# A change to a kernel

A Trainium2 kernel in raw Bass. Each change is traced through the code before it is run; then its result is given, and at the end why.

## The inputs

From the reference program:

~~~python
D_MODEL = 1024
BATCH = 1
SEQ = 1024
DEPTH = 2
DEC_BATCH = 8
DEC_SEQ = 4
PAST_LEN = 8192
PAGE_SIZE = 128
MIX_W = D_MODEL
N_MIXERS = 4
BRANCH_W = MIX_W // N_MIXERS
S5_CH = 16
S5_GROUPS = BRANCH_W // S5_CH
S5_STATE = 64
HGRN_HEADS = 4
HGRN_DK = 64
HGRN_DV = BRANCH_W // HGRN_HEADS
MLSTM_HEADS = 4
MLSTM_DH = BRANCH_W // MLSTM_HEADS
RET_HEADS = 4
RET_DK = 32
RET_DV = BRANCH_W // RET_HEADS
ROPE_BASE = 10000.0
CHUNK = 64
EPS = 1e-6
LOGI_PAD = -1e30
PROJ_SIZES = (
    BRANCH_W, BRANCH_W,
    HGRN_HEADS * HGRN_DK, HGRN_HEADS * HGRN_DK, BRANCH_W, BRANCH_W,
    BRANCH_W, BRANCH_W, BRANCH_W, BRANCH_W, MLSTM_HEADS, MLSTM_HEADS, BRANCH_W,
    RET_HEADS * RET_DK, RET_HEADS * RET_DK, BRANCH_W, BRANCH_W,
)
D_IN = sum(PROJ_SIZES)
kernel_name = 'hymba_style_s5_hgrn2_mlstm_retnet_step'
~~~

The reference program's inputs, by name, type and shape:

~~~text
x_prompt: float32 [1, 1024, 1024]
x_sample: float32 [8, 4, 1024]
state_s5_re: float32 [2, 8, 16, 64]
state_s5_im: float32 [2, 8, 16, 64]
state_hgrn: float32 [2, 8, 4, 64, 64]
state_mlstm_C: float32 [2, 8, 4, 64, 64]
state_mlstm_n: float32 [2, 8, 4, 64]
state_mlstm_m: float32 [2, 8, 4]
state_ret: float32 [2, 8, 4, 32, 64]
norm_w: float32 [2, 1024]
w_in: float32 [2, 1024, 3592]
w_out: float32 [2, 1024, 1024]
final_norm_w: float32 [1024]
s5_lambda_re: float32 [2, 16, 64]
s5_lambda_im: float32 [2, 16, 64]
s5_B_re: float32 [2, 16, 64, 16]
s5_B_im: float32 [2, 16, 64, 16]
s5_C_re: float32 [2, 16, 16, 64]
s5_C_im: float32 [2, 16, 16, 64]
s5_D: float32 [2, 256]
s5_log_dt: float32 [2, 16]
s5_w_glu: float32 [2, 256, 256]
hgrn_lb_logits: float32 [2, 256]
mlstm_b_i: float32 [2, 4]
mlstm_b_f: float32 [2, 4]
~~~

## The kernel

This version passes the check below. Parts that the changes do not touch are left out, as marked.

~~~python
from contextlib import ExitStack
import numpy as np
import concourse.bass as bass
from concourse import mybir
F32 = mybir.dt.float32
F32R = mybir.dt.float32r
U8 = mybir.dt.uint8
ALU = mybir.AluOpType
ACT = mybir.ActivationFunctionType
AX = mybir.AxisListType.X
P = 128
D = 1024
KT = D // P
SEQ, DEPTH, NB, DSEQ = 1024, 2, 8, 4
PAST = 8192
HALF = SEQ // 2
TS = NB * DSEQ
W = HALF + TS
WP = HALF + P
CH = 128
NCH = HALF // CH
WC = 264
D_IN = 3592
EPS = 1e-6
BLOCKS = [
# ... lines 26 to 33 left out
BLOCK = {b[0]: b for b in BLOCKS}
class Signal:
    def __init__(self, nc, ctx, name, keys, unit=1):
        self.sem = ctx.enter_context(nc.semaphore(name))
        self.name, self.unit, self.fired, self.keys = name, unit, set(), list(keys)
        self.value = {k: unit * (i + 1) for i, k in enumerate(self.keys)}
    def inc(self, key):
        assert key in self.value and key not in self.fired, (self.name, key)
        self.fired.add(key)
        return self.sem, self.unit
    def at(self, key):
        return self.sem, self.value[key]
class Chain:
    def __init__(self, nc, ctx, name):
        self.sem, self.n = ctx.enter_context(nc.semaphore(name)), 0
    def inc(self):
        self.n += 1
        return self.sem, 1
    def now(self):
        return self.sem, self.n
class Bank:
    def __init__(self, nc, ctx, name, uses, tensor):
        self.t = tensor
        self.full = Signal(nc, ctx, name + "_full", uses)
        self.free = Signal(nc, ctx, name + "_free", uses)
    def claim(self, pe, key):
        i = self.full.keys.index(key)
        if i:
            pe.wait_ge(*self.free.at(self.full.keys[i - 1]))
def pieces_of_block(n, name):
    odd = n % 2
    kinds = ([(j, m) for j in range(2) for m in range(1 + odd)] if BLOCK[name][3] == "ch"
             else [(t,) for t in range(NCH + odd)])
    return [(n, name) + k for k in kinds]
def weave(a, b):
    def groups(steps):
        out = []
        for x in steps:
            if out and (x[1] in ("A0", "A1", "P", "N", "u", "store") or x[1] is None or isinstance(x[1], tuple) and x[1][0] == "take"):
                out[-1].append(x)
            else:
                out.append([x])
        return out
# ... lines 77 to 88 left out
    def project(n, br, after=None):
        out, late = [], []
        for b in BLOCKS:
            if b[0][:2] == br and br in parts:
                ks = pieces_of_block(n, b[0])
                for k in ks:
                    out += [(("proj", n, b[0]), ("mm", k))] + late
                    late = [(("proj", n, b[0]), ("take", k))]
                late += (after or {}).get(b[0], [])
        return out + late
# ... lines 99 to 121 left out
    def norm(n):
        return [(("norm", n), t) for t in range(NCH + n % 2)]
    def outs(n):
        return [(("out", n), (n, b, t)) for b in range(4) for t in range(NCH + n % 2)]
    def s5set(l):
        return [(("s5set", l), x) for x in ("c", "v", "w", "s")] if "s5" in parts else []
    def s5(n, stages):
        return [(("s5", n), x) for x in stages] if "s5" in parts else []
# ... lines 130 to 150 left out
LEVELS = [64, 32, 16, 8, 4, 2, 1]
NL = len(LEVELS)
SLEV = [2, 1]
DLEV = [16, 8, 4, 2, 1]
DB = 32
CONST = {}
# ... lines 157 to 177 left out
    at, cols = 0, []
    for k, a in parts.items():
        a = np.asarray(a, np.float32)
        full = np.zeros((P, a.shape[1]), np.float32)
# ... lines 182 to 203 left out
def trunk_kernel(nc, inp, out, parts=("hg", "ml", "rt", "s5")):
    plan = make_plan(parts)
    ctx = ExitStack()
    with ctx:
        def sb(name, shape, dt=F32):
            return ctx.enter_context(nc.sbuf_tensor(name, shape, dt))
        def signal(name, keys, unit=1):
            return Signal(nc, ctx, name, keys, unit)
        def tiles_of(n):
            return range(NCH + n % 2)
        def chunk_len(c):
            return CH if c < NCH else TS
        def cols(c):
            return slice(c * CH, c * CH + chunk_len(c))
        def outs_of(n):
            return [(n, b, t) for b in range(4) for t in tiles_of(n)]
# ... lines 220 to 228 left out
        for s, part in plan:
# ... lines 230 to 246 left out
        def decayed_q(c):
            return ex.rearrange("p (a x) -> p a x", a=2) if c < NCH else hq2[:, :, 2 * HALF:2 * W]
        def mix_rows(br, n):
            if br == "hg" and n % 2:
                return [8, 9]
            return {"s5": [0, 1], "hg": [2, 3], "ml": [4, 5], "rt": [6, 7]}[br]
        def mix_order(n):
            return [k for br in ("s5", "hg", "ml", "rt") for k in mix_rows(br, n)]
        score_keys, upd_keys, aux_keys = [], [], []
        for s, part in plan:
# ... lines 257 to 285 left out
        psum = ctx.enter_context(nc.psum_tensor("psum", [P, 8, 512], F32))
        PB = [Bank(nc, ctx, f"proj{i}", [k for k in proj_uses if bank_of[k] == i], psum[:, i, :]) for i in range(3)]
        scores = Bank(nc, ctx, "scores", score_keys, psum[:, 3:5, :])
        outb = Bank(nc, ctx, "outb", mixes, psum[:, 5, :])
        aux = Bank(nc, ctx, "aux", aux_keys, psum[:, 6, :])
        upd = Bank(nc, ctx, "upd", upd_keys, psum[:, 7, :])
        const = sb("const", [P, inp["c_packed"].shape[1]])
        cm = sb("cm", [P, inp["c_masks"].shape[1]], U8)
        def C(name):
            at, rows, width = CONST[name]
            return const[0:rows, at:at + width]
        ident = C("ident")
# ... lines 298 to 311 left out
        ST = sb("ST", [P, 4, CH])
# ... lines 313 to 322 left out
        QE = sb("QE", [P, NL, 2, CH])
# ... lines 324 to 331 left out
            def __init__(self, name, size):
                self.t, self.at, self.size, self.name = sb(name, [P, size]), 0, size, name
            def take(self, *shape, rows=P):
                n = int(np.prod(shape))
                v = self.t[0:rows, self.at:self.at + n]
                self.at += n
                assert self.at <= self.size, (self.name, self.at)
                if len(shape) > 1:
                    names = "abcd"[:len(shape)]
                    v = v.rearrange(f"p ({' '.join(names)}) -> p {' '.join(names)}", **dict(zip(names[1:], shape[1:])))
                return v
        R1, R2 = Carve("r1", 8480), Carve("r2", 10200)
        cm_wide = R1.take(inp["c_masks"].shape[1])
        R1.at = 0
        hq, hk, hcum = R1.take(2 * W), R1.take(2 * W), R1.take(2 * W)
        hv, hgate = R1.take(5, 256), R1.take(5, 256)
        at = R1.at
        E = R1.take(10, 2 * CH)
        R1.at = at
        hf, hu = R1.take(2 * W), R1.take(2 * W)
        R1.at = 0
        rq, rk = R1.take(4, W), R1.take(W)
        rv, rgate = R1.take(5, 256), R1.take(5, 256)
        at = R1.at
        rtab, rtmp = R1.take(4, W), R1.take(2, HALF)
        R1.at = at
# ... lines 358 to 362 left out
        G_, SP_, M_, WK_, A_ = range(5)
        R2.at = 0
# ... lines 365 to 367 left out
        at = R2.at
        ct = [R2.take(8 * 9 * 16) for _ in range(2)]
        R2.at = at
        cWT = R2.take(8, 2, P)
        cK = cW.rearrange("p r q s c -> p (r q s c)")[0:16, :].rearrange("p (g x) -> p g x", g=16)
        R2.at = 0
        ux, U = R2.take(2, W), R2.take(16, 72)
        sG = R2.take(2, 8, 64)
        at = R2.at
        sX, sE = R2.take(2, 8, 65), R2.take(2, 8, 64)
        R2.at = at
        yT = R2.take(2, W)
        R2.at = at + 8 * 65 * 2 + 1024
        sMx = R2.take(16 * P)
        sWT, sT = sMx.rearrange("p (q r x) -> p q r x", q=8, r=2), sMx.rearrange("p (g x) -> p g x", g=16)
        at = R2.at
        sV = R2.take(2, 8, P)
        R2.at = at
        stmp = [R2.take(8, 64) for _ in range(2)]
        R2.at = at
        yg = R2.take(2, W)
        R2.at = at + 2048
        wglu = R2.take(2, 256)
        sX0 = R2.take(2, 8, NB)
        sXf = R2.take(2, 8, NB)
        Yall = sG.rearrange("p r q b -> p (r q b)")
        Ys = sb("Ys", [64, 16, NB])
        gt = U.rearrange("p g b -> p (g b)")[:, 0:2 * W].rearrange("p (j w) -> p j w", j=2)
        s5c = sb("s5c", [P, DEPTH, 3, 8])
        s5v = sb("s5v", [P, 26, 16])
        s5i = sb("s5i", [P, 16], mybir.dt.int32)
        s5x = sb("s5x", [P, 2, 8])
        s5d = sb("s5d", [P, DEPTH, 2])
        s5p = sb("s5p", [P, 2, 16, 9])
        Tm = nc.dram_tensor("Tm", (DEPTH, 16, P, P), F32, kind="Internal").ap()
        WTm = nc.dram_tensor("WTm", (DEPTH, P, 16 * P), F32, kind="Internal").ap()
        VTm = nc.dram_tensor("VTm", (DEPTH, P, 2, 8, P), F32, kind="Internal").ap()
        Em = nc.dram_tensor("Em", (DEPTH, P, 1024), F32, kind="Internal").ap()
        ud = nc.dram_tensor("ud", (256, W), F32, kind="Internal").ap()
        yd = nc.dram_tensor("yd", (256, W), F32, kind="Internal").ap()
        gate_of = {"hg": hgate, "rt": rgate, "ml": mgate}
        x1 = nc.dram_tensor("x1", (SEQ + TS, D), F32, kind="Internal").ap()
        x2 = nc.dram_tensor("x2", (SEQ + TS, D), F32, kind="Internal").ap()
        def x_rows(x, n, t):
            return x[n % 2 * HALF + t * P:n % 2 * HALF + (t + 1) * P, :] if t < NCH else x[SEQ:SEQ + TS, :]
        def x_src(n, t):
            if n >= 2:
                return x_rows(x1, n, t)
            return x_rows(inp["x_prompt"][0], n, t) if t < NCH else inp["x_sample"].rearrange("b s d -> (b s) d")
# ... lines 417 to 443 left out
        hg_mixes = [m for m in mixes if m[0] == "hg"]
# ... lines 445 to 471 left out
        s5n = [s for s in steps if s[0] == "s5"]
# ... lines 473 to 477 left out
        set_dve = signal("set_dve", [s + (i,) for s in s5sets for i in ("E", "V", "W")])
        set_out = signal("set_out", [s + (i,) for s in s5sets for i in range(11)], 16)
        set_zero = signal("set_zero", [(t, l) for t in range(1, 8) for l in range(DEPTH)], 16)
        s5_in = {i: signal(f"s5_in_{i}", s5n, 16) for i in ("E", "W", "G", "T", "V", "Y")}
        s5_u = signal("s5_u", [s + (i,) for s in s5n for i in range(8 + 4 * (s[1] % 2))], 16)
        s5_us = signal("s5_us", s5n, 16)
        s5_xi = signal("s5_xi", [s + (i, b) for s in s5n if s[1] % 2 for i in range(2) for b in range(NB)], 16)
        s5_y = signal("s5_y", [s + (i,) for s in s5n for i in range(8 + 4 * (s[1] % 2))], 16)
        s5_clear = signal("s5_clear", s5n)
        s5_rot = signal("s5_rot", s5n)
        s5_lin = signal("s5_lin", s5n)
        s5_act = signal("s5_act", [s + (i,) for s in s5n for i in ("sq", "tanh")])
        s5_dve = signal("s5_dve", [s + (i,) for s in s5n for i in ("skip", "cube", "gelu", "mixed")])
        s5_out = signal("s5_out", [s + (i, b) for s in s5n if s[1] % 2 for i in range(2) for b in ["p", *range(NB)]], 16)
        def piece_psum(key):
            if BLOCK[key[1]][3] == "ch":
                c0, width = (0, HALF) if key[0] % 2 == 0 else ((0, HALF // 2), (HALF // 2, W - HALF // 2))[key[3]]
                return PB[bank_of[key]].t[:, 0:width], c0, width
            lo, hi = (0, P) if key[2] < NCH else (P - TS, P)
            return PB[bank_of[key]].t[lo:hi, 0:BLOCK[key[1]][2]], key[2], hi - lo
        def before(keys, key, back=1):
            i = keys.index(key)
            return keys[i - back] if i >= back else None
        def split_after(s, part):
            if s[0] == "norm":
                return part == 1 and s[1] == 0
            i = None
            if s[0] == "proj" and part == ("mm", pieces_of_block(*s[1:])[0]):
                i = w_loads.index(s[1:]) + 1
            if s[0] == "out" and part[1:] == (3, 1):
                i = w_loads.index((s[1], "wo", 3)) + 1
            return i is not None and i < len(w_loads) and w_loads[i][1] != "wo"
        def levels(c):
            return LEVELS if c < NCH else SLEV
        def halves(ap, w):
            return ap.rearrange("p (m g w) -> p m g w", g=2, w=w)
        def chunk(buf, c):
            return buf[:, c * 2 * CH:c * 2 * CH + 2 * chunk_len(c)]
        def by_chunk(buf, j, at, ln, rows=slice(0, P)):
            hi = min(at + ln, HALF)
            main = buf[rows, 0:2 * HALF].rearrange("p (c j t) -> p c j t", j=2, t=CH)[:, at // CH:hi // CH, j]
            out = [(main, lambda v: v[:, 0:hi - at].rearrange("p (c t) -> p c t", t=CH))]
            if at + ln > HALF:
                out.append((buf[rows, 2 * HALF + j * TS:2 * HALF + (j + 1) * TS], lambda v: v[:, HALF - at:ln]))
            return out
# ... lines 523 to 525 left out
        def _(sp):
# ... lines 527 to 544 left out
            def load_until(i):
                while loads and len(w_loads) - len(loads) <= i:
                    load_weights()
# ... lines 548 to 560 left out
            def stored(n):
                for s in range(3):
                    ks = [k for k in out_pieces if k[0] <= n and oslot[k] == s]
                    sp.wait_ge(*xo_out[s].at(ks[-1]))
            def norm_weights(n):
                src = inp["final_norm_w"] if n == "final" else inp["norm_w"][n // 2]
                sp.dma_start(normw[:, :], src.rearrange("(o d) -> o d", o=1).broadcast_to([P, D])).then_inc(*nw_in.inc(n))
# ... lines 568 to 571 left out
            sp.dma_start(lb[:, 0:4].rearrange("p (l j) -> p l j", l=2),
                         inp["hgrn_lb_logits"].rearrange("l (j p) -> p l j", p=P)).then_inc(*const_in.inc(2))
            sp.dma_start(gb[:, 0:2], inp["mlstm_b_i"].rearrange("l h -> h l")).then_inc(*const_in.inc(3))
            sp.dma_start(gb[:, 2:4], inp["mlstm_b_f"].rearrange("l h -> h l")).then_inc(*const_in.inc(4))
            load_x((0, 1))
            load_until(1)
            if s5n:
                v3 = lambda i: s5v[:, i, :].rearrange("p (l q) -> p l q", l=DEPTH)
                for l in range(DEPTH):
                    sp.dma_start(v3(0)[:, l], inp["s5_lambda_re"][l].rearrange("(q a) p -> (a p) q", a=2)).then_inc(*vec_in.inc(4 * l))
                    sp.dma_start(v3(1)[:, l], inp["s5_lambda_im"][l].rearrange("(q a) p -> (a p) q", a=2)).then_inc(*vec_in.inc(4 * l + 1))
                    for a in range(2):
                        sp.dma_start(v3(2)[64 * a:64 * a + 64, l], inp["s5_log_dt"][l].rearrange("(o q a) -> a o q", a=2, o=1)[a].broadcast_to([64, 8])
                                     ).then_inc(*vec_in.inc(4 * l + 2 + a))
                sp.dma_start(s5d[:, :, :], inp["s5_D"].rearrange("l (j p) -> p l j", p=P)).then_inc(*vec_in.inc(8))
            def permuted(ap, t):
                a = ap.rearrange("(g c) w -> c g w", c=16)
                return a[:, :, t * 64:(t + 1) * 64] if t < 8 else a[:, :, HALF + (t - 8) * NB:HALF + (t - 7) * NB]
            for s, part in plan:
                if s[0] == "s5set" and part == "c":
                    l = s[1]
                    if l:
                        sp.wait_ge(*s5_dve.at(("s5", 0, "mixed")))
                    for ri, nm in enumerate(("re", "im")):
                        sp.dma_start(cB[:, ri], inp["s5_B_" + nm][l].rearrange("(q a) p c -> (a p) q c", a=2)).then_inc(*set_in.inc(s + (ri,)))
                        for d in range(2):
                            sp.dma_start(cCn[:, ri, :, 64 * d:64 * d + 64], inp["s5_C_" + nm][l].rearrange("(f g) c p -> (g c) f p", f=2)
                                         ).then_inc(*set_in.inc(s + (2 + 2 * ri + d,)))
                    for t in range(1, 8) if l == 0 else ():
                        z = mixT[0:16, :, :].rearrange("p k w -> p (k w)")[:, 0:16 * 16 * t].rearrange("p (g x) -> p g x", g=16)
# ... lines 602 to 616 left out
                elif s[0] == "s5" and part == "u":
# ... lines 618 to 635 left out
                    sp.wait_ge(*s5_us.at(s))
                    sp.wait_ge(*s5_clear.at(s))
                    for t in range(nt):
                        dst = U[16 * t:16 * t + 16, :, 0:64] if t < 8 else U[16 * (t - 4):16 * (t - 3), :, 64:72]
                        sp.dma_start(dst, permuted(ud, t)).then_inc(*s5_u.inc(s + (t,)))
                    if odd:
                        for ri, nm in enumerate(("re", "im")):
                            for b in range(NB):
                                v = inp["state_s5_" + nm][l, b].rearrange("(q a) p -> (a p) q", a=2)
                                sp.dma_start(sX0[:, ri, :, b], v).then_inc(*s5_xi.inc(s + (ri, b)))
                    sp.dma_start(wglu, inp["s5_w_glu"][l].rearrange("(k p) c -> p k c", p=P)).then_inc(*s5_in["G"].inc(s))
                elif s[0] == "s5" and part == "y":
                    n, l = s[1], s[1] // 2
                    sp.wait_ge(*scores.full.at(s + (0,)))
                    if n % 2:
                        sp.wait_ge(*upd.full.at(s + ("w",)))
# ... lines 652 to 654 left out
                elif s[0] == "s5" and part == "s":
# ... lines 656 to 663 left out
                        src = (Yall[16 * t:16 * t + 16, :].rearrange("p (g b) -> p g b", g=16) if t < 8
                               else Ys[16 * (t - 8):16 * (t - 7), :, :])
                        sp.dma_start(permuted(yd, t), src).then_inc(*s5_y.inc(s + (t,)))
                    sp.wait_ge(*s5_y.at(s + (nt - 1,)))
                    sp.dma_start(yT[:, :, 0:Wn], yd[:, 0:Wn].rearrange("(j p) w -> p j w", p=P)).then_inc(*s5_in["Y"].inc(s))
                    if odd:
                        for ri, nm in enumerate(("re", "im")):
                            sp.dma_start(out["p_s5_" + nm][l, 0].rearrange("(q a) p -> (a p) q", a=2), s5x[:, ri, :]).then_inc(*s5_out.inc(s + (ri, "p")))
                            for b in range(NB):
                                sp.dma_start(out["d_s5_" + nm][l, b].rearrange("(q a) p -> (a p) q", a=2), sXf[:, ri, :, b]).then_inc(*s5_out.inc(s + (ri, b)))
                elif s[0] == "norm":
                    n = s[1]
                    if part == 0:
                        if n >= 1:
                            sp.wait_ge(*rot_done.at(n - 1))
                        if n >= 2:
# ... lines 680 to 686 left out
                elif s[0] == "proj" and part == ("mm", pieces_of_block(*s[1:])[0]):
                    n = s[1]
                    load_until(w_loads.index(s[1:]) + 2)
                    if s[2] == "ml_ifg" and n % 2:
                        if n // 2:
                            sp.wait_ge(*pre_dve.at(("mlpre", n - 2, 0)))
                        sp.dma_start(m0[:, :], inp["state_mlstm_m"][n // 2].rearrange("b h -> h b")).then_inc(*m_in.inc(n // 2))
                    if s[2] == "rt_qk":
                        m = [m for m in hg_mixes if m[1] == n]
                        if m:
                            sp.wait_ge(*y_done.at(m[-1]))
                        else:
                            sp.wait_ge(*PB[bank_of[("norm", n, tiles_of(n)[-1], 1)]].full.at(("norm", n, tiles_of(n)[-1], 1)))
                        sp.dma_start(rtab, inp["c_rot"][n % 2].rearrange("p (k w) -> p k w", k=4)).then_inc(*tab_in.inc(n))
                elif s[0] == "mlpre" and part == "store" and s[1] % 2:
                    l = s[1] // 2
# ... lines 703 to 780 left out
        def _(pool):
# ... lines 782 to 786 left out
            def split_low():
                b = blocks.pop(0)
                prev = before(in_blocks, b, 2)
                if prev is not None:
                    pool.wait_ge(*PB[bank_of[last_piece[prev]]].full.at(last_piece[prev]))
                pool.wait_ge(*whi_done.at(b))
                width = BLOCK[b[1]][2]
                nc.gpsimd.tensor_tensor(wlo[:, hslot[b], :, 0:width], wraw[:, wslot[b], :, 0:width],
                                        whi[:, hslot[b], :, 0:width].bitcast(F32), ALU.subtract).then_inc(*wlo_done.inc(b))
            def power(k):
                s = tslot[k]
                pool.wait_ge(*ssq_done.at(k))
                nc.gpsimd.tensor_scalar(rstd[:, s:s + 1], ssq[:, s:s + 1], 1.0 / D, EPS, ALU.mult, ALU.add).then_inc(*pool_done.inc())
                pool.wait_ge(*pool_done.now())
                nc.gpsimd.tensor_tensor(rstd[:, s:s + 1], rstd[:, s:s + 1], epow[:, 0:1], ALU.pow).then_inc(*rstd_done.inc(k))
            for s, part in plan:
# ... lines 803 to 821 left out
                elif s in mixes and part == "N":
                    T = chunk_len(s[2])
# ... lines 824 to 831 left out
        def _(act):
# ... lines 833 to 835 left out
            def split_high():
                b = blocks.pop(0)
                prev = before(in_blocks, b, 2)
                if prev is not None:
                    act.wait_ge(*PB[bank_of[last_piece[prev]]].full.at(last_piece[prev]))
                act.wait_ge(*wr_in[wslot[b]].at(b))
                width = BLOCK[b[1]][2]
                nc.scalar.activation(whi[:, hslot[b], :, 0:width], wraw[:, wslot[b], :, 0:width], ACT.Copy).then_inc(*whi_done.inc(b))
            def square_sum(k):
                act.wait_ge(*xt_in[tslot[k]].at(k))
                prev = before(all_tiles, k, 2)
                if prev is not None:
                    act.wait_ge(*rstd_done.at(prev))
                r = P if k[1] != (NCH if k[0] != "final" else 2 * NCH) else TS
                if before(all_tiles, k):
                    act.wait_ge(*ssq_done.at(before(all_tiles, k)))
                nc.scalar.activation(th[0:r, :, :].rearrange("p a b -> p (a b)"), xt[0:r, tslot[k], :], ACT.Square,
                                     accum_out=ssq[0:r, tslot[k]:tslot[k] + 1]).then_inc(*ssq_done.inc(k))
# ... lines 854 to 857 left out
            def take_piece(k):
# ... lines 859 to 890 left out
                elif name == "ml_q":
                    act.wait_ge(*ml_clear.at(n))
                    for par in range(2):
                        r = slice(par * 64, par * 64 + 64)
                        nc.scalar.activation(mq[r, 2 * k[2] + par, at:at + ln], ps[r, :], ACT.Copy).then_inc(
                            *(done if par else act_done.inc()))
                elif name == "ml_k":
                    nc.scalar.activation(mk[:, k[2], at:at + ln], ps, ACT.Copy, scale=0.125).then_inc(*done)
                elif name == "ml_v":
                    nc.scalar.activation(mvv[0:ln, at, :, 0:64], ps.rearrange("p (h v) -> p h v", h=4), ACT.Copy).then_inc(*done)
                elif name == "ml_o":
                    nc.scalar.activation(mo[0:ln, at, :], ps, ACT.Tanh, scale=0.5).then_inc(*done)
                elif name == "s5_x":
                    hi = min(at + ln, HALF)
                    parts_ = [(at, hi, 8, 0)] + [(HALF, W, DSEQ, HALF)] * (at + ln > HALF)
                    for a, e, tau, base in parts_:
                        size = HALF if base == 0 else TS
                        dst = ux[:, k[2], base:base + size].rearrange("p (t b) -> p t b", t=tau)[:, :, (a - base) // tau:(e - base) // tau]
                        nc.scalar.activation(dst, ps[:, a - at:e - at].rearrange("p (b t) -> p t b", t=tau), ACT.Copy).then_inc(
                            *(done if a == parts_[-1][0] else act_done.inc()))
                elif name in ("hg_i", "rt_v"):
                    nc.scalar.activation((hv if name == "hg_i" else rv)[0:ln, at, :], ps, ACT.Copy).then_inc(*done)
            for s, part in plan:
                if s[0] == "norm":
# ... lines 915 to 924 left out
                    for g in range(2):
                        u = ("norm", n, t, g)
                        act.wait_ge(*PB[bank_of[u]].full.at(u))
                        nc.scalar.activation(hhi[:, 4 * g:4 * g + 4, t * P:t * P + r],
                                             PB[bank_of[u]].t.rearrange("p (k c) -> p k c", k=4)[:, :, 0:r],
                                             ACT.Copy).then_inc(*hhi_done.inc((n, t, g)))
                if split_after(s, part):
                    split_high()
                if s[0] == "proj" and part[0] == "take":
                    take_piece(part[1])
                elif s[0] == "s5set" and part == "c":
# ... lines 936 to 944 left out
                    for ri in range(2):
                        for f in range(2):
                            for a in range(2):
                                src = aux.t[64 * a:64 * a + 64, (2 * ri + f) * P:(2 * ri + f + 1) * P].rearrange("p (q a c) -> p q a c", q=4, a=2)[:, :, a, :]
                                fin = ri == f == a == 1
                                nc.scalar.activation(cCT[64 * a:64 * a + 64, ri, 4 * f:4 * f + 4, :], src, ACT.Copy).then_inc(
                                    *(aux.free.inc(s + ("C",)) if fin else act_done.inc()))
                elif s[0] == "s5set" and part == "w":
                    for ri in range(2):
                        act.wait_ge(*scores.full.at(s + (ri,)))
                        for b in range(2):
                            nc.scalar.activation(cWT[:, 4 * b:4 * b + 4, ri, :], scores.t[:, b, :].rearrange("p (q x) -> p q x", q=4), ACT.Copy).then_inc(
                                *(scores.free.inc(s + (ri,)) if b else act_done.inc()))
                    for r in range(2):
                        act.wait_ge(*scores.full.at(s + (2 + r,)))
                        for a in range(2):
                            dst = cK.rearrange("p (q a) x -> p q a x", a=2)[:, 4 * r:4 * r + 4, a, :]
                            nc.scalar.activation(dst, scores.t[0:16, a, :].rearrange("p (q x) -> p q x", q=4), ACT.Copy).then_inc(
                                *(scores.free.inc(s + (2 + r,)) if a else act_done.inc()))
                elif s[0] == "s5" and part == "y":
                    n = s[1]
                    odd = n % 2
                    k = s + (1,)
                    act.wait_ge(*scores.full.at(k))
                    if odd:
                        act.wait_ge(*aux.full.at(s + ("y",)))
                    Yv = Yall.rearrange("p (q a b) -> p q a b", q=8, a=2)
                    Ysv = Ys.rearrange("p (q a) b -> p q a b", a=2)
                    for a in range(2):
                        nc.scalar.activation(Yv[:, :, a, :], scores.t[:, a, :].rearrange("p (q b) -> p q b", q=8), ACT.Copy).then_inc(
                            *(scores.free.inc(k) if a else act_done.inc()))
                    if odd:
                        act.wait_ge(*upd.full.at(s + ("y",)))
                        nc.scalar.activation(Ysv[:, :, 0, :], upd.t[0:64, 0:8 * NB].rearrange("p (q b) -> p q b", q=8), ACT.Copy).then_inc(*upd.free.inc(s + ("y",)))
                        nc.scalar.activation(Ysv[:, :, 1, :], aux.t[0:64, 0:8 * NB].rearrange("p (q b) -> p q b", q=8), ACT.Copy).then_inc(*aux.free.inc(s + ("y",)))
                elif s[0] == "s5" and part == "g":
                    Wn = HALF + TS * (s[1] % 2)
                    act.wait_ge(*s5_dve.at(s + ("skip",)))
                    nc.scalar.activation(gt[:, :, 0:Wn], yT[:, :, 0:Wn], ACT.Square).then_inc(*s5_act.inc(s + ("sq",)))
                    act.wait_ge(*s5_dve.at(s + ("cube",)))
# ... lines 985 to 1037 left out
                elif s in mixes and part == "A0":
                    n, c = s[1:]
                    T = chunk_len(c)
# ... lines 1041 to 1069 left out
                elif s in mixes and part == "B0":
                    br, n, c = s
                    T = chunk_len(c)
# ... lines 1073 to 1104 left out
                elif s in mixes and part == "D":
                    br, n, c = s
                    T = chunk_len(c)
# ... lines 1108 to 1114 left out
        def _(dve):
            keep_phase = []
            def settle():
                dve.wait_ge(*dve_done.now())
# ... lines 1119 to 1134 left out
            def scale_rows(k):
                sl = tslot[k]
                r = P if k[1] != (NCH if k[0] != "final" else 2 * NCH) else TS
                dve.wait_ge(*rstd_done.at(k))
                nc.vector.scalar_tensor_tensor(xt[0:r, sl, :], xt[0:r, sl, :], rstd[0:r, sl:sl + 1], normw[0:r, :],
                                               ALU.mult, ALU.mult).then_inc(*h_done.inc(k))
# ... lines 1141 to 1186 left out
            for s, part in plan:
# ... lines 1188 to 1222 left out
                    def tt(o, a, b, op):
                        nc.vector.tensor_tensor(o, a, b, op).then_inc(*dve_done.inc())
# ... lines 1225 to 1240 left out
                    def ts(o, a, x, y, op0, op1=None):
                        (nc.vector.tensor_scalar(o, a, x, y, op0, op1) if op1 is not None else nc.vector.tensor_scalar(o, a, x, None, op0)).then_inc(*dve_done.inc())
                        settle()
# ... lines 1244 to 1262 left out
                        def less_turns(ph):
                            ts(T2, ph, 1 / (2 * np.pi), 12582912.0, ALU.mult, ALU.add)
                            ts(T2, T2, -12582912.0, None, ALU.add)
                            for piece in (6.28125, 2 * np.pi - 6.28125):
                                nc.vector.scalar_tensor_tensor(ph, T2, -piece, ph, ALU.mult, ALU.add).then_inc(*dve_done.inc())
                                settle()
# ... lines 1269 to 1373 left out
                elif s[0] == "s5" and part == "w":
                    n, l = s[1], s[1] // 2
                    odd = n % 2
                    def tt(o, a, b, op, inc=None):
                        nc.vector.tensor_tensor(o, a, b, op).then_inc(*(inc or dve_done.inc()))
                    if not odd:
                        if n:
                            dve.wait_ge(*s5_out.at(("s5", n - 1, 1, NB - 1)))
                        nc.vector.memset(s5x[:, :, :], 0.0).then_inc(*dve_done.inc())
                    wr, wi = (scores.t[:, i, :].rearrange("p (q b) -> p q b", q=8) for i in range(2))
                    Er, Ei = sE[:, 0], sE[:, 1]
                    t, u = stmp
                    dve.wait_ge(*s5_in["E"].at(s))
                    dve.wait_ge(*scores.full.at(s + (0,)))
# ... lines 1388 to 1398 left out
                    for i in range(2):
                        for q in range(8):
                            nc.vector.tensor_tensor_scan(sG[:, i, q, :], s5c[:, l, 2, q:q + 1].broadcast_to([P, 64]), sG[:, i, q, :],
                                                         s5x[:, i, q:q + 1], ALU.mult, ALU.add).then_inc(*dve_done.inc())
                    nc.vector.tensor_copy(sX[:, :, :, 0], s5x[:, :, :]).then_inc(*dve_done.inc())
                    settle()
                    tt(t, Er, sG[:, 0], ALU.mult)
# ... lines 1406 to 1410 left out
                    tt(u, Ei, sG[:, 0], ALU.mult)
                    settle()
                    tt(sX[:, 1, :, 1:65], t, u, ALU.subtract)
                    settle()
                    nc.vector.tensor_copy(s5x[:, :, :], sX[:, :, :, 64]).then_inc(*dve_done.inc())
                    if odd:
                        dve.wait_ge(*s5_xi.at(s + (1, NB - 1)))
                        dve.wait_ge(*upd.full.at(s + ("w",)))
                        A = [s5c[:, l, i, :].rearrange("p (q o) -> p q o", o=1).broadcast_to([P, 8, NB]) for i in range(2)]
                        t8, u8 = (x[:, :, 0:NB] for x in stmp)
                        ws = upd.t[:, 0:16 * NB].rearrange("p (r q b) -> p r q b", r=2, q=8)
                        for i, op in ((0, ALU.subtract), (1, ALU.add)):
                            settle()
                            tt(t8, A[0], sX0[:, i], ALU.mult)
                            tt(u8, A[1], sX0[:, 1 - i], ALU.mult)
                            settle()
                            tt(sXf[:, i], t8, u8, op)
                        settle()
                        tt(sXf, sXf, ws, ALU.add, upd.free.inc(s + ("w",)))
                        dve.wait_ge(*upd.free.at(s + ("w",)))
                    settle()
                    nc.vector.memset(small[0:1, 57:58], 0.0).then_inc(*s5_rot.inc(s))
                elif s[0] == "s5" and part == "g":
                    n, l = s[1], s[1] // 2
                    Wn = HALF + TS * (n % 2)
# ... lines 1436 to 1521 left out
                    def per_chunk(slot, lo, hi, w):
                        return rows[:, slot, lo:hi].rearrange("p (c w) -> p c w", w=w)
# ... lines 1524 to 1542 left out
                elif s in mixes and part == "A1":
# ... lines 1544 to 1549 left out
                    nc.vector.tensor_copy(hdec[:, c % 2, :, 0:nb], E[:, 8, 0:2 * T].rearrange("p (j t) -> p j t", j=2)[:, :, L - 1:T:L]).then_inc(*dve_done.inc())
                    for i, w in enumerate(levels(c)):
                        ks = [halves(v, w)[:, :, 0] for v in (E[:, i, 0:2 * T], chunk(hk, c))]
                        nc.vector.tensor_tensor(ks[0], ks[0], ks[1], ALU.mult).then_inc(*dve_done.inc())
                    nc.vector.tensor_tensor(E[:, 7, 0:2 * T], E[:, 7, 0:2 * T], chunk(hk, c), ALU.mult).then_inc(*dve_done.inc())
                    dve.wait_ge(*hg_pad.at(n))
                    q2 = hq2[:, :, c * 2 * CH:c * 2 * CH + 2 * T]
                    for i, w in enumerate(levels(c)):
                        e2 = E[:, i, 0:2 * T].rearrange("p (o m g w) -> p o m g w", o=1, g=2, w=w)[:, :, :, 1].broadcast_to([P, 2, T // w, w])
                        nc.vector.tensor_tensor(QE[:, i, :, 0:T].rearrange("p a (m w) -> p a m w", w=w), e2,
                                                q2.rearrange("p a (m g w) -> p a m g w", g=2, w=w)[:, :, :, 1], ALU.mult).then_inc(*dve_done.inc())
                    settle()
                    nc.vector.memset(small[0:1, 61:62], 0.0).then_inc(*hg_prod.inc(s))
                    if prev:
                        dve.wait_ge(*outb.full.at(prev))
                    nc.vector.tensor_tensor(decayed_q(c), E[:, 8, 0:2 * T].rearrange("p (o x) -> p o x", o=1).broadcast_to([P, 2, 2 * T]),
                                            q2, ALU.mult).then_inc(*hg_qd.inc(s))
                elif s in hg_mixes and part == "P":
                    c = s[2]
                    T = chunk_len(c)
# ... lines 1570 to 1573 left out
                    if c == NCH:
                        dve.wait_ge(*outb.full.at(before(mixes, s)))
                    dve.wait_ge(*scores.full.at(s + (0,)))
                    ls = DLEV if c < NCH else SLEV
# ... lines 1578 to 1593 left out
                elif s in mixes and part == "B0" and s[0] != "hg":
                    br, n, c = s
                    T = chunk_len(c)
                    prev = before(mixes, s)
                    stt = ST if c < NCH else STs
                    if prev:
                        dve.wait_ge(*outb.full.at(prev))
                    if br == "rt":
                        dve.wait_ge(*scores.full.at(s + (0,)))
# ... lines 1603 to 1617 left out
                elif s in mixes and part == "N":
# ... lines 1619 to 1662 left out
                    if nb == 1:
# ... lines 1664 to 1668 left out
                        else:
                            S = S_hg if br == "hg" else S_ml
# ... lines 1671 to 1724 left out
        def _(pe):
            pe.wait_ge(*const_in.at(4))
            pe.wait_ge(*pool_setup.at("all"))
            for s, part in plan:
# ... lines 1729 to 1774 left out
                elif s[0] == "s5set" and part == "w":
                    pe.wait_ge(*set_dve.at(s + ("W",)))
                    for ri in range(2):
                        scores.claim(pe, s + (ri,))
                        for q in range(8):
                            mm = nc.tensor.transpose(scores.t[:, q // 4, q % 4 * P:(q % 4 + 1) * P], cW[:, ri, q].rearrange("p s c -> p (s c)"), ident)
                        mm.then_inc(*scores.full.inc(s + (ri,)))
                    for r in range(2):
                        scores.claim(pe, s + (2 + r,))
# ... lines 1784 to 1790 left out
                elif s[0] == "s5" and part == "w":
# ... lines 1792 to 1802 left out
                    if odd:
                        upd.claim(pe, s + ("w",))
                        for ri in range(2):
                            for q in range(8):
                                for a in range(2):
                                    mm = nc.tensor.matmul(upd.t[64 * a:64 * a + 64, (8 * ri + q) * NB:(8 * ri + q + 1) * NB], sWT[:, q, ri, 64 * a:64 * a + 64],
                                                          U[:, 2 * q + a, 64:72], start=True, stop=True)
                        mm.then_inc(*upd.full.inc(s + ("w",)))
                elif s[0] == "s5" and part == "y":
                    odd = s[1] % 2
                    pe.wait_ge(*s5_in["T"].at(s))
                    pe.wait_ge(*s5_in["V"].at(s))
                    pe.wait_ge(*s5_rot.at(s))
                    scores.claim(pe, s + (1,))
# ... lines 1817 to 1819 left out
                            o = scores.t[:, a, q * 64:(q + 1) * 64]
                            nc.tensor.matmul(o, sT[:, 2 * q + a, :], U[:, 2 * q + a, 0:64], start=True, stop=False)
                            nc.tensor.matmul(o, sV[h, 0, q, :], sX[h, 0, q, 0:64], start=False, stop=False)
                            mm = nc.tensor.matmul(o, sV[h, 1, q, :], sX[h, 1, q, 0:64], start=False, stop=True)
                    mm.then_inc(*scores.full.inc(s + (1,)))
                    if odd:
                        for a, bank in enumerate((upd, aux)):
                            bank.claim(pe, s + ("y",))
                            h = slice(64 * a, 64 * a + 64)
                            for q in range(8):
                                o = bank.t[0:64, q * NB:(q + 1) * NB]
                                nc.tensor.matmul(o, sT[:, 2 * q + a, 64:128], U[:, 2 * q + a, 64:72], start=True, stop=False)
                                nc.tensor.matmul(o, sV[h, 0, q, 0:64], sX0[h, 0, q, :], start=False, stop=False)
                                mm = nc.tensor.matmul(o, sV[h, 1, q, 0:64], sX0[h, 1, q, :], start=False, stop=True)
# ... lines 1834 to 1869 left out
                    def v(h):
                        if br == "ml":
                            return mvv[0:T, c, h, :]
                        return (hv if br == "hg" else rv)[0:T, c, h * 64:h * 64 + 64]
                    def q(h):
                        if br == "hg":
                            return decayed_q(c)[:, h % 2, h // 2 * T:h // 2 * T + T]
                        return (rq if br == "rt" else mq)[:, h, cc]
                    def state(h, b=None):
                        j = 0 if br == "rt" else h // 2
                        if b is not None:
                            return sst[:, j, b, 0:dv]
                        return S_rt[:, :] if br == "rt" else (S_hg if br == "hg" else S_ml)[:, j, :]
# ... lines 1883 to 1886 left out
                            def score(o, i, k0, kn, q0, qn):
                                return nc.tensor.matmul(o.rearrange("p (a x) -> p a x", a=2), E[:, i, k0:k0 + kn], QE[:, i, :, q0:q0 + qn], start=True, stop=True)
# ... lines 1889 to 2004 left out
                elif s in mixes and part == "D":
                    br, n, c = s
                    T = chunk_len(c)
# ... lines 2008 to 2031 left out
OUTPUTS = {
# ... lines 2033 to 2040 left out
def kernel(**inputs):
    import concourse.bacc as bacc
    from concourse.bass_utils import run_bass_kernel_spmd
    nc = bacc.Bacc("TRN2", target_bir_lowering=False, num_devices=1, dynamic_dma_scratch_size=1024)
    packed, masks, rot = constants()
    arrays = {"c_packed": packed, "c_masks": masks, "c_rot": rot}
    arrays.update({k: np.ascontiguousarray(v) for k, v in inputs.items()})
    inp = {k: nc.dram_tensor("in_" + k, a.shape, mybir.dt.from_np(a.dtype), kind="ExternalInput").ap() for k, a in arrays.items()}
    out = {k: nc.dram_tensor("out_" + k, shape, F32, kind="ExternalOutput").ap() for k, shape in OUTPUTS.items()}
    trunk_kernel(nc, inp, out)
    r = run_bass_kernel_spmd(nc, [{"in_" + k: a for k, a in arrays.items()}], core_ids=[0])
    return tuple(r.results[0]["out_" + k] for k in OUTPUTS)
~~~

## The check

Each version is built for the chip and then run in the instruction-level simulator with its race detector on. The run must end, and the outputs must be finite and agree with the reference within bounds. A version can fail by a data race, a semaphore race, a deadlock, NaN or inf, wrong values, a read of memory that it has not written, or a refusal by the build. The simulator fills memory that was never written with NaN and refuses most reads of bytes that still belong to an earlier tile.

## Change 1, to the kernel above

~~~diff
--- before.py
+++ after.py
@@ -389,7 +389,8 @@
         R2.at = at + 2048
         wglu = R2.take(2, 256)
         sX0 = R2.take(2, 8, NB)
-        sXf = R2.take(2, 8, NB)
+        sXf = R2.take(2, NB, 8)
+        state_rows = QE.rearrange("p l a t -> p (l a t)")[:, 0:6 * P].rearrange("p (k r x) -> p k r x", k=3, r=2)
         Yall = sG.rearrange("p r q b -> p (r q b)")
         Ys = sb("Ys", [64, 16, NB])
         gt = U.rearrange("p g b -> p (g b)")[:, 0:2 * W].rearrange("p (j w) -> p j w", j=2)
@@ -481,14 +482,16 @@
         s5_in = {i: signal(f"s5_in_{i}", s5n, 16) for i in ("E", "W", "G", "T", "V", "Y")}
         s5_u = signal("s5_u", [s + (i,) for s in s5n for i in range(8 + 4 * (s[1] % 2))], 16)
         s5_us = signal("s5_us", s5n, 16)
-        s5_xi = signal("s5_xi", [s + (i, b) for s in s5n if s[1] % 2 for i in range(2) for b in range(NB)], 16)
+        s5_xi = signal("s5_xi", [s + (i,) for s in s5n if s[1] % 2 for i in range(2)], 16)
+        s5_x0 = signal("s5_x0", [s for s in s5n if s[1] % 2])
+        s5_rows = signal("s5_rows", [s + (i,) for s in s5n if s[1] % 2 for i in ("d", "p")])
         s5_y = signal("s5_y", [s + (i,) for s in s5n for i in range(8 + 4 * (s[1] % 2))], 16)
         s5_clear = signal("s5_clear", s5n)
         s5_rot = signal("s5_rot", s5n)
         s5_lin = signal("s5_lin", s5n)
         s5_act = signal("s5_act", [s + (i,) for s in s5n for i in ("sq", "tanh")])
         s5_dve = signal("s5_dve", [s + (i,) for s in s5n for i in ("skip", "cube", "gelu", "mixed")])
-        s5_out = signal("s5_out", [s + (i, b) for s in s5n if s[1] % 2 for i in range(2) for b in ["p", *range(NB)]], 16)
+        s5_out = signal("s5_out", [s + (i, b) for s in s5n if s[1] % 2 for i in range(2) for b in "dp"], 16)
         def piece_psum(key):
             if BLOCK[key[1]][3] == "ch":
                 c0, width = (0, HALF) if key[0] % 2 == 0 else ((0, HALF // 2), (HALF // 2, W - HALF // 2))[key[3]]
@@ -639,10 +642,10 @@
                         dst = U[16 * t:16 * t + 16, :, 0:64] if t < 8 else U[16 * (t - 4):16 * (t - 3), :, 64:72]
                         sp.dma_start(dst, permuted(ud, t)).then_inc(*s5_u.inc(s + (t,)))
                     if odd:
+                        sp.wait_ge(*outb.full.at([m for m in hg_mixes if m[1] == n][-1]))
                         for ri, nm in enumerate(("re", "im")):
-                            for b in range(NB):
-                                v = inp["state_s5_" + nm][l, b].rearrange("(q a) p -> (a p) q", a=2)
-                                sp.dma_start(sX0[:, ri, :, b], v).then_inc(*s5_xi.inc(s + (ri, b)))
+                            v = inp["state_s5_" + nm][l].rearrange("b (q a) p -> (b q) (a p)", a=2)
+                            sp.dma_start(state_rows[0:64, 0, ri, :], v).then_inc(*s5_xi.inc(s + (ri,)))
                     sp.dma_start(wglu, inp["s5_w_glu"][l].rearrange("(k p) c -> p k c", p=P)).then_inc(*s5_in["G"].inc(s))
                 elif s[0] == "s5" and part == "y":
                     n, l = s[1], s[1] // 2
@@ -667,10 +670,10 @@
                     sp.wait_ge(*s5_y.at(s + (nt - 1,)))
                     sp.dma_start(yT[:, :, 0:Wn], yd[:, 0:Wn].rearrange("(j p) w -> p j w", p=P)).then_inc(*s5_in["Y"].inc(s))
                     if odd:
+                        sp.wait_ge(*s5_rows.at(s + ("p",)))
                         for ri, nm in enumerate(("re", "im")):
-                            sp.dma_start(out["p_s5_" + nm][l, 0].rearrange("(q a) p -> (a p) q", a=2), s5x[:, ri, :]).then_inc(*s5_out.inc(s + (ri, "p")))
-                            for b in range(NB):
-                                sp.dma_start(out["d_s5_" + nm][l, b].rearrange("(q a) p -> (a p) q", a=2), sXf[:, ri, :, b]).then_inc(*s5_out.inc(s + (ri, b)))
+                            sp.dma_start(out["d_s5_" + nm][l].rearrange("b (q a) p -> (b q) (a p)", a=2), state_rows[0:64, 1, ri, :]).then_inc(*s5_out.inc(s + (ri, "d")))
+                            sp.dma_start(out["p_s5_" + nm][l, 0].rearrange("(q a) p -> q (a p)", a=2), state_rows[0:8, 2, ri, :]).then_inc(*s5_out.inc(s + (ri, "p")))
                 elif s[0] == "norm":
                     n = s[1]
                     if part == 0:
@@ -961,6 +964,10 @@
                             dst = cK.rearrange("p (q a) x -> p q a x", a=2)[:, 4 * r:4 * r + 4, a, :]
                             nc.scalar.activation(dst, scores.t[0:16, a, :].rearrange("p (q x) -> p q x", q=4), ACT.Copy).then_inc(
                                 *(scores.free.inc(s + (2 + r,)) if a else act_done.inc()))
+                elif s in s5_x0.value and part == "w":
+                    act.wait_ge(*upd.full.at(s + ("w",)))
+                    nc.scalar.activation(sX0.rearrange("p r q b -> p r b q"), upd.t[:, P:2 * P].rearrange("p (r b q) -> p r b q", r=2, b=NB),
+                                         ACT.Copy).then_inc(*s5_x0.inc(s))
                 elif s[0] == "s5" and part == "y":
                     n = s[1]
                     odd = n % 2
@@ -975,6 +982,8 @@
                             *(scores.free.inc(k) if a else act_done.inc()))
                     if odd:
                         act.wait_ge(*upd.full.at(s + ("y",)))
+                        nc.scalar.activation(state_rows[0:64, 1], upd.t[0:64, P:3 * P].rearrange("p (r x) -> p r x", r=2), ACT.Copy).then_inc(*s5_rows.inc(s + ("d",)))
+                        nc.scalar.activation(state_rows[0:8, 2], aux.t[0:8, P:3 * P].rearrange("p (r x) -> p r x", r=2), ACT.Copy).then_inc(*s5_rows.inc(s + ("p",)))
                         nc.scalar.activation(Ysv[:, :, 0, :], upd.t[0:64, 0:8 * NB].rearrange("p (q b) -> p q b", q=8), ACT.Copy).then_inc(*upd.free.inc(s + ("y",)))
                         nc.scalar.activation(Ysv[:, :, 1, :], aux.t[0:64, 0:8 * NB].rearrange("p (q b) -> p q b", q=8), ACT.Copy).then_inc(*aux.free.inc(s + ("y",)))
                 elif s[0] == "s5" and part == "g":
@@ -1378,7 +1387,7 @@
                         nc.vector.tensor_tensor(o, a, b, op).then_inc(*(inc or dve_done.inc()))
                     if not odd:
                         if n:
-                            dve.wait_ge(*s5_out.at(("s5", n - 1, 1, NB - 1)))
+                            dve.wait_ge(*s5_out.at(("s5", n - 1, 1, "p")))
                         nc.vector.memset(s5x[:, :, :], 0.0).then_inc(*dve_done.inc())
                     wr, wi = (scores.t[:, i, :].rearrange("p (q b) -> p q b", q=8) for i in range(2))
                     Er, Ei = sE[:, 0], sE[:, 1]
@@ -1414,19 +1423,20 @@
                     settle()
                     nc.vector.tensor_copy(s5x[:, :, :], sX[:, :, :, 64]).then_inc(*dve_done.inc())
                     if odd:
-                        dve.wait_ge(*s5_xi.at(s + (1, NB - 1)))
+                        dve.wait_ge(*s5_x0.at(s))
                         dve.wait_ge(*upd.full.at(s + ("w",)))
                         A = [s5c[:, l, i, :].rearrange("p (q o) -> p q o", o=1).broadcast_to([P, 8, NB]) for i in range(2)]
                         t8, u8 = (x[:, :, 0:NB] for x in stmp)
+                        new = sXf.rearrange("p r b q -> p r q b")
                         ws = upd.t[:, 0:16 * NB].rearrange("p (r q b) -> p r q b", r=2, q=8)
                         for i, op in ((0, ALU.subtract), (1, ALU.add)):
                             settle()
                             tt(t8, A[0], sX0[:, i], ALU.mult)
                             tt(u8, A[1], sX0[:, 1 - i], ALU.mult)
                             settle()
-                            tt(sXf[:, i], t8, u8, op)
-                        settle()
-                        tt(sXf, sXf, ws, ALU.add, upd.free.inc(s + ("w",)))
+                            tt(new[:, i], t8, u8, op)
+                        settle()
+                        tt(new, new, ws, ALU.add, upd.free.inc(s + ("w",)))
                         dve.wait_ge(*upd.free.at(s + ("w",)))
                     settle()
                     nc.vector.memset(small[0:1, 57:58], 0.0).then_inc(*s5_rot.inc(s))
@@ -1553,6 +1563,8 @@
                         nc.vector.tensor_tensor(ks[0], ks[0], ks[1], ALU.mult).then_inc(*dve_done.inc())
                     nc.vector.tensor_tensor(E[:, 7, 0:2 * T], E[:, 7, 0:2 * T], chunk(hk, c), ALU.mult).then_inc(*dve_done.inc())
                     dve.wait_ge(*hg_pad.at(n))
+                    if c == 0 and ("s5", n - 1, 1, "p") in s5_out.value:
+                        dve.wait_ge(*s5_out.at(("s5", n - 1, 1, "p")))
                     q2 = hq2[:, :, c * 2 * CH:c * 2 * CH + 2 * T]
                     for i, w in enumerate(levels(c)):
                         e2 = E[:, i, 0:2 * T].rearrange("p (o m g w) -> p o m g w", o=1, g=2, w=w)[:, :, :, 1].broadcast_to([P, 2, T // w, w])
@@ -1807,6 +1819,9 @@
                                 for a in range(2):
                                     mm = nc.tensor.matmul(upd.t[64 * a:64 * a + 64, (8 * ri + q) * NB:(8 * ri + q + 1) * NB], sWT[:, q, ri, 64 * a:64 * a + 64],
                                                           U[:, 2 * q + a, 64:72], start=True, stop=True)
+                        for ri in range(2):
+                            pe.wait_ge(*s5_xi.at(s + (ri,)))
+                            mm = nc.tensor.transpose(upd.t[:, P + 64 * ri:P + 64 * ri + 64], state_rows[0:64, 0, ri, :], ident[0:64, 0:64])
                         mm.then_inc(*upd.full.inc(s + ("w",)))
                 elif s[0] == "s5" and part == "y":
                     odd = s[1] % 2
@@ -1823,8 +1838,12 @@
                             mm = nc.tensor.matmul(o, sV[h, 1, q, :], sX[h, 1, q, 0:64], start=False, stop=True)
                     mm.then_inc(*scores.full.inc(s + (1,)))
                     if odd:
+                        upd.claim(pe, s + ("y",))
+                        aux.claim(pe, s + ("y",))
+                        for ri in range(2):
+                            nc.tensor.transpose(aux.t[0:8, P + P * ri:2 * P + P * ri], s5x[:, ri, :], ident)
+                            nc.tensor.transpose(upd.t[0:64, P + P * ri:2 * P + P * ri], sXf[:, ri].rearrange("p b q -> p (b q)"), ident)
                         for a, bank in enumerate((upd, aux)):
-                            bank.claim(pe, s + ("y",))
                             h = slice(64 * a, 64 * a + 64)
                             for q in range(8):
                                 o = bank.t[0:64, q * NB:(q + 1) * NB]
~~~

### Trace

1. The diff, in order:
 - `sXf` becomes `[P, 2, NB, 8]`; `state_rows` is a new view of `QE`.
 - `s5_xi` shrinks to two keys per odd step; `s5_x0` and `s5_rows` are new; `s5_out` has keys (ri, "d"/"p").
 - SP in "u" waits on `outb.full`, then issues two DMAs into `state_rows[0:64, 0, ri, :]`.
 - SP in "s" waits on `s5_rows` and stores from slots 1 and 2.
 - ACT in "w" copies `upd.t[:, P:2*P]` to `sX0`; ACT in "y" copies `upd`/`aux` columns 128:384 to `state_rows`.
 - DVE in "w" has a new final `s5_out` key, waits on `s5_x0`, and writes `sXf` through the view `new`.
 - DVE in "A1" waits on `s5_out` before writing `QE`.
 - PE in "w" waits on `s5_xi` and runs two transposes; PE in "y" claims both banks early and runs four transposes.

2. `state_rows` and `sXf`. `QE` is `[P, 7, 2, 128]`, 1792 fp32 per partition. The view takes 6*128 = 768 of them, split 3 x 2 x 128, inside the tensor. `sXf` keeps 128 elements per partition, so no R2 offset moves.

3. Do the DRAM views match the layout? A state slice at `[l]` is b, (q a), p with strides 1024, 64, 1 over 8 x 16 x 64. (b q) merges because 8*128 = 1024, giving 64 rows; (a p) merges into 128 columns. A transpose then puts a*64+p on partitions and b*8+q on columns, the partition order of the removed DMAs. For ri = 1 the output is columns 192:256 of `upd`. ACT reads 128:256 as (r b q) and writes `sX0` viewed as p r b q, so every (r, q, b) lands correctly. The prompt store has 8 rows of q by 128 columns, also right.

4. PE operands. `state_rows[0:64, 0, ri, :]` is 64 x 128 with `ident[0:64, 0:64]`, output 128 x 64. `s5x[:, ri, :]` is 128 x 8, output 8 x 128; `sXf[:, ri]` merges to 128 x 64, output 64 x 128. The columns reach at most 3*128 = 384 of 512, inside one bank. All are fp32, and the identity's rows match the contraction size.

5. Does a transpose disturb a partial sum through the written bits? In "w" the matmuls are single ones with `start=True, stop=True`, complete before the transposes. In "y" the transposes come before the groups, and each group starts with `start=True`. The Trainium skill's page on PSUM says `first_mm` clears bits, not data, so columns 128:384 keep their values. Closed.

6. Bank overlap in "w": PE increments `upd.full` on the last transpose. ACT waits for it and reads 128:256. DVE waits on `s5_x0`, which ACT's copy increments, before it touches `upd`. ACT and DVE therefore do not overlap in the bank, and DVE's `upd.free` also covers ACT's read.

7. Bank overlap in "y": `upd.claim` waits for the free of an earlier use, as does `aux.claim`. ACT waits on `aux.full` for this step before anything else in the odd path, then on `upd.full`. Its two new reads precede the copies that fire `upd.free` and `aux.free`. The frees cover them, as ACT is a strict FIFO. Moving `aux.claim` ahead of the `upd` matmuls adds no printed cycle: ACT needed `aux.full` before reading `upd` already.

8. `QE` reuse. Could `state_rows` overwrite live `QE` data? SP waits for `outb.full` of the last hg mix of the same n; PE's score matmuls precede it and complete in order. ACT's writes to slots 1 and 2 follow PE work that itself waited on `s5_xi`. For n = 2, chunk 0, DVE waits for `s5_out` at (s5, 1, 1, "p") before the first `QE` product. Slot 0's readers at n = 1 are behind that wait too, through `s5_rows`. Whether the plan places hg before s5 "u"/"w" in both SP's and PE's streams is decided in `make_plan` and `weave`, which are left out; no cycle is shown by printed lines.

9. `s5_out` values: keys run (0,d), (0,p), (1,d), (1,p), at 16, 32, 48, 64 for n = 1. SP increments in that order. Both DVE waits use (1,"p"), the total 64. The next increments belong to n = 3, whose loads wait on hg work at n = 3, which is after the DVE wait. No later DMA can fill the count.

10. `s5_rows` reaches 1 at "d" and 2 at "p" for n = 1, both from ACT. SP waits for "p", so both copies have completed.

11. `s5_xi` values. Keys for n = 1 are (0) at 16 and (1) at 32; for n = 3 they are 48 and 64. SP issues:
 `sp.dma_start(state_rows[0:64, 0, ri, :], v).then_inc(*s5_xi.inc(s + (ri,)))`
 for ri = 0 and 1 with nothing between them. PE does
 `pe.wait_ge(*s5_xi.at(s + (ri,)))`
 then the transpose, inside `for ri in range(2)`. On the first trip PE waits for 16 and reads `state_rows[0:64, 0, 0, :]`. Can 16 be reached with DMA 0 unfinished? Both DMAs are in flight on one semaphore, each adding 16 in parts. The Trainium skill's DMA page says exactly this: with two DMAs in flight on one semaphore, a wait for the first's 16 can pass on early completions of the second, and completion is not FIFO per issuing engine. Nothing orders DMA 1's increments after PE's wait: SP waits for nothing between the two issues.

12. Is there another wait that closes it? PE's preceding waits in "w" are partly left out, but the printed lines show no producer signal that would follow DMA 0 alone, and a hidden wait for the full 32 would make the in-loop waits pointless. The removed code waited only for `s + (1, NB - 1)`, the total of all sixteen DMAs, which is unambiguous. The second trip, at 32, is a total and is sound; the same pattern repeats at n = 3 with 48. The defect stays open, and also leaves the transpose's read of slot 0 unordered with DMA 0's write.

13. `sX0` and `s5x` lifetimes: ACT writes `sX0` behind `upd.full`, which is behind the DMAs SP issued after its clear waits. PE reads `sX0` after `s5_rot`, behind DVE's wait on `s5_x0`. `sXf` and `s5x` are written by DVE before `settle()` and `s5_rot`, for which PE waits. Closed.

14. Weighing. Layouts, shapes, banks and the `QE` guard hold. The fault found is the intermediate wait on `s5_xi`, which increments of either in-flight DMA can meet. It is structural, whatever the data timing, and, if PE's wait is met, comes ahead of any later plan-order deadlock. With the race detector on, the forecast is a semaphore race on `s5_xi`; a data race on `state_rows` slot 0 is the same defect under another name.

Verdict before the run: it fails with a semaphore race (chance of passing: 14 in 100).

### Result

The version failed with a semaphore race.

~~~text
SemaphoreRace: PE (I-18271) waits for semaphore $185 s5_xi >= 48, which can be met by SP (I-830) (incremented it to 48) and also by SP (I-831) (incremented it to 64): on hardware the wait may pass after either.
~~~

## Trying a fix

Step 11 found this fault. The reported wait for `s5_xi` >= 48 is its n = 3 instance: PE's `ri = 0` trip, with I-830 and I-831 as SP's two unseparated loads, which count to 48 and 64. PE needs the step's total, `s + (1,)`, before either transpose. One wait there suffices without serializing the loads.

~~~diff
--- before.py
+++ after.py
@@ -1820,6 +1820,6 @@
                                     mm = nc.tensor.matmul(upd.t[64 * a:64 * a + 64, (8 * ri + q) * NB:(8 * ri + q + 1) * NB], sWT[:, q, ri, 64 * a:64 * a + 64],
                                                           U[:, 2 * q + a, 64:72], start=True, stop=True)
+                        pe.wait_ge(*s5_xi.at(s + (1,)))
                         for ri in range(2):
-                            pe.wait_ge(*s5_xi.at(s + (ri,)))
                             mm = nc.tensor.transpose(upd.t[:, P + 64 * ri:P + 64 * ri + 64], state_rows[0:64, 0, ri, :], ident[0:64, 0:64])
                         mm.then_inc(*upd.full.inc(s + ("w",)))
~~~

PE now waits for 32 at n = 1 and 64 at n = 3, which need both loads of the step in full. The n = 3 loads come after an `outb.full` wait on later PE work, so they cannot fill the count of 32. No count or key changes, and both loads are issued without needing these transposes. The remaining risk is a hidden second fault: another use of `QE` or the plan order in left-out lines. The printed orderings hold, so passing is likely. Chance of passing: 84 in 100.

The patched version passed the check.

The run confirms that waiting once for the step's total removes the race and that no second fault shows in the simulator; the patched version was not run on a chip. The patch cures the fault and keeps the rest of the change. It gives up the chance for the `ri = 0` transpose to overlap the second load. One semaphore for each load would keep that overlap. The printed lines show no other wait to mend.

## Why change 1 failed

The Trainium skill's page on DMA gives the deciding rule: where DMAs in flight share a semaphore, an intermediate count does not tell which one has landed, and completion is not FIFO per issuing engine. Before the change the only wait on these loads was DVE's, for the key `s + (1, NB - 1)`, the total of the step. By that page a chip could be harmed too, by a stale read in the transpose; not run.

The trace in hindsight. The forecast of a semaphore race on `s5_xi` was right, and step 11 decided it; it also gave the n = 3 value that the message names.

In the first odd step the wait is for 16. That wait has the same form, but no message reports it.

Step 8 left the stream order to `make_plan` and `weave`, and step 12 argued past left-out waits by guess. The result settles step 12 for n = 3: no hidden wait ordered the two loads. The patched version keeps everything else in the change, so the plan-order deadlock that steps 8 and 14 left open does not occur in the simulator. The data race on slot 0 that step 14 names is the same defect, and the patched version lacks it.

To carry over. When a change lets several DMAs issued back to back share one semaphore, check that each consumer waits for the total of the batch in flight; with both still in flight, a wait at the earlier DMA's value can be met by either, and a semaphore of its own mends it, as does ordering the later DMA's increments after that wait or after the earlier DMA's completion.
